# Hybrid block of spatial gating, sparse attention and memory attention

A Trainium2 kernel in Tile, and a series of changes to it. Each change is traced through the code, then its result is given.

The kernel normalises 512 tokens of width 2048 and a 256-row memory, then runs three gated branches: memory attention, top-128 sparse attention and spatial gating. Their sum goes through `w_out` and is added to x. Weights stream through SP DMAs into `raw`, are split into high and low F32R parts by ScalarE and VectorE, and feed TensorE in three-term products that accumulate in four `acc` PSUM banks. Smaller work (norms, rope, attention, gating) is written as generators in a deque, and `pump` interleaves their steps with the weight loops by a cost budget, while `finish` drains the deque through one generator before its results are needed. Large SBUF tiles share seven `b8` slots and scratch tiles share four `s2` slots; semaphores derived from each tile's reads and writes order the engines.

## The inputs

The reference program's inputs, by name, type and shape:

~~~text
x: float32 [1, 512, 2048]
mem: float32 [1, 256, 2048]
positions: int32 [1, 512]
norm_gain: float32 [1, 2048]
w_in: float32 [1, 2048, 14928]
gmlp_ln_gain: float32 [1, 1024]
gmlp_ln_bias: float32 [1, 1024]
spatial_w: float32 [1, 8, 128, 128]
spatial_b: float32 [1, 8, 128]
w_branch_a: float32 [1, 1024, 2048]
q_norm_gain: float32 [1, 128]
k_norm_gain: float32 [1, 128]
idx_k_ln_gain: float32 [1, 64]
idx_k_ln_bias: float32 [1, 64]
w_branch_b: float32 [1, 1024, 2048]
mem_norm_gain: float32 [1, 2048]
w_mem_kv: float32 [1, 2048, 2048]
mem_q_norm_gain: float32 [1, 256]
mem_k_norm_gain: float32 [1, 256]
w_branch_m: float32 [1, 1024, 2048]
w_out: float32 [1, 2048, 2048]
~~~

## The kernel

This version passes the check below.

~~~python
from collections import deque
from contextlib import ExitStack
import concourse.bass as bass
import concourse.tile as tile
from concourse import mybir
from concourse.masks import make_identity
from concourse._compat import with_exitstack
F32 = mybir.dt.float32
F32R = mybir.dt.float32r
BF16 = mybir.dt.bfloat16
I32 = mybir.dt.int32
AF = mybir.ActivationFunctionType
OP = mybir.AluOpType
AX = mybir.AxisListType
P = 128
D = 2048
T = 512
NT = T // P
KT = D // P
MEM = 256
EPS = 1e-6
TOPK = 128
FILL = -3.0e38
NEG = -1.0e30
O_AU, O_AV, O_AZ = 0, 1024, 2048
O_BQ, O_BK = 3072, 4096
O_BZ = 4608
O_IQ, O_IK = 5632, 6656
O_MQ, O_MZ = 6736, 7760
O_GA, O_GB, O_GM = 8784, 10832, 12880
D_IN = 14928
INV_FREQ = [
    1.0, 0.44036659598350525, 0.1939227432012558, 0.08539710193872452,
    0.03760603070259094, 0.016560440883040428, 0.007292664609849453, 0.0032114461064338684,
    0.0014142135623842478, 0.0006227724370546639, 0.00027424818836152554, 0.00012076973507646471,
    5.3182957344688475e-05, 2.34199997066753e-05, 1.0313385246263351e-05, 4.541670477919979e-06,
]
@with_exitstack
def hybrid_block(ctx: ExitStack, tc: tile.TileContext, a, out):
    nc = tc.nc
    V, S, G, PE, SP = nc.vector, nc.scalar, nc.gpsimd, nc.tensor, nc.sync
    pool = lambda name, bufs, **k: ctx.enter_context(tc.tile_pool(name=name, bufs=bufs, **k))
    const = pool("const", 1)
    hpool = pool("hpool", 1)
    ypool = pool("ypool", 1)
    wpool = pool("wpool", 3)
    big = pool("big", 7)
    mid = pool("mid", 4)
    tiny = pool("tiny", 4)
    ps_acc = pool("ps_acc", 4, space=bass.MemoryType.PSUM)
    ps_aux = pool("ps_aux", 4, space=bass.MemoryType.PSUM)
    dram = pool("dram", 1, space=bass.MemoryType.DRAM)
    def big8(shape, dt=F32):
        return big.tile(shape, dt, tag="b8", name="b8", padded_shape=[P, 2048] if len(shape) == 2 else None)
    def mid2(shape, dt=F32):
        return mid.tile(shape, dt, tag="s2", name="s2")
    def acc_bank():
        return ps_acc.tile([P, 512], F32, tag="acc", name="acc")
    def aux_bank():
        return ps_aux.tile([P, 512], F32, tag="aux", name="aux")
    tasks = deque()
    def submit(gen):
        tasks.append(gen)
        return gen
    credit = [0]
    def pump(budget):
        credit[0] += budget
        while credit[0] > 0 and tasks:
            try:
                credit[0] -= next(tasks[0])
            except StopIteration:
                tasks.popleft()
        if not tasks:
            credit[0] = 0
    def finish(gen):
        while gen in tasks:
            credit[0] = 0
            pump(1)
    ident = const.tile([P, P], F32, name="ident")
    make_identity(nc, ident)
    def row_bcast(name, src, n, eng=G):
        t = const.tile([P, n], F32, name=name)
        eng.dma_start(t, src.partition_broadcast(P) if src.ndim == 1 else src.to_broadcast([P, n]))
        return t
    CK = 2
    def split(hi, lo, src):
        S.copy(hi, src)
        V.tensor_tensor(lo, src, hi.bitcast(F32), op=OP.subtract)
    def chunks(w, c0, width, ktiles, with_load=None):
        wv = w.rearrange("(k p) c -> p k c", p=P)
        for k0 in range(0, ktiles, CK):
            raw = wpool.tile([P, CK, 512], F32, tag="raw", name="raw")
            if with_load:
                with_load(k0)
            for kk in range(CK) if with_load and k0 == 0 else (slice(0, CK),):
                k = k0 + kk if kk in range(CK) else slice(k0, k0 + CK)
                SP.dma_start(raw[:, kk, :width], wv[:, k, c0:c0 + width])
            for kk in range(CK):
                hi = wpool.tile([P, 512], F32R, tag="whi", name="whi", bufs=4)
                lo = wpool.tile([P, 512], F32R, tag="wlo", name="wlo", bufs=4)
                split(hi[:, :width], lo[:, :width], raw[:, kk, :width])
                yield k0 + kk, hi, lo
    def three(ps, lh, ll, rh, rl, first, last):
        PE.matmul(ps, lhsT=lh, rhs=rh, start=first, stop=False)
        PE.matmul(ps, lhsT=lh, rhs=rl, start=False, stop=False)
        PE.matmul(ps, lhsT=ll, rhs=rh, start=False, stop=last)
    def token_major(w, c0, act, ktiles, toks, width=512, budget=1900, make=None, with_load=None):
        ah, al = act
        ps = [acc_bank() for _ in toks]
        for k, hi, lo in chunks(w, c0, width, ktiles, with_load):
            if make:
                make(k)
            for i, t in enumerate(toks):
                ts = slice(t * P, (t + 1) * P)
                three(ps[i][:, :width], ah[:, k, ts], al[:, k, ts], hi[:, :width], lo[:, :width],
                      k == 0, k == ktiles - 1)
            pump(budget)
        return ps
    def feature_major(w, c0, act, ktiles, width=512, budget=1900):
        ah, al = act
        fs = [(f, min(P, width - f)) for f in range(0, width, P)]
        ps = [acc_bank() for _ in fs]
        for k, hi, lo in chunks(w, c0, width, ktiles):
            for i, (f, m) in enumerate(fs):
                PE.matmul(ps[i][:m], lhsT=hi[:, f:f + m], rhs=ah[:, k, :], start=(k == 0), stop=False)
                PE.matmul(ps[i][:m], lhsT=hi[:, f:f + m], rhs=al[:, k, :], start=False, stop=False)
                PE.matmul(ps[i][:m], lhsT=lo[:, f:f + m], rhs=ah[:, k, :], start=False, stop=(k == ktiles - 1))
            pump(budget)
        return ps
    def staggered(items, *stages):
        states = [list(it) for it in items]
        for i in range(len(states) + len(stages) - 1):
            for n in (0, *range(len(stages) - 1, 0, -1)):
                if 0 <= i - n < len(states):
                    yield stages[n](*states[i - n])
    def rstd(sums, n, scale, wide=False):
        if wide:
            t, r, u = mid2([P, n]), mid2([P, n]), mid2([P, n])
        else:
            t, r, u = (tiny.tile([P, n], F32, name=m, bufs=2) for m in ("rs_t", "rs_r", "rs_u"))
        V.tensor_scalar(t, sums, scale, EPS, op0=OP.mult, op1=OP.add)
        S.activation(u, t, AF.Sqrt)
        V.reciprocal(r, u)
        V.tensor_tensor(u, r, r, op=OP.mult)
        V.tensor_tensor(u, u, t, op=OP.mult)
        V.tensor_scalar(u, u, -0.5, 1.5, op0=OP.mult, op1=OP.add)
        V.tensor_tensor(r, r, u, op=OP.mult)
        return r
    mTh = ypool.tile([P, KT, MEM], F32R, tag="yh", name="mTh")
    mTl = ypool.tile([P, KT, MEM], F32R, tag="yl", name="mTl")
    hTh = hpool.tile([P, KT, T], F32R, tag="hh", name="hTh")
    hTl = hpool.tile([P, KT, T], F32R, tag="hl", name="hTl")
    hT = (hTh, hTl)
    w_in = a["w_in"]
    ones = const.tile([P, P], F32, name="ones")
    V.memset(ones, 1.0)
    mem_g = const.tile([P, KT], F32, name="mem_g")
    S.dma_start(mem_g, a["mem_norm_gain"])
    x_g = const.tile([P, KT], F32, name="x_g")
    S.dma_start(x_g, a["norm_gain"])
    score_all = const.tile([P, 9 * P], F32, name="score")
    mem_sq = score_all[:, :MEM]
    G.memset(mem_sq, 0.0)
    mem_raw = [big8([P, KT // 2, MEM]) for _ in range(2)]
    def mem_load(k):
        SP.dma_start(mem_raw[k // 8][:, k % 8:k % 8 + CK, :], a["mem"][:, k:k + CK, :])
    def mem_tile(k):
        m = mem_raw[k // 8][:, k % 8, :]
        S.activation(mTh[:, k, :], m, AF.Copy, scale=mem_g[:, k:k + 1])
        V.scalar_tensor_tensor(mTl[:, k, :], m, mem_g[:, k:k + 1], mTh[:, k, :].bitcast(F32),
                               op0=OP.mult, op1=OP.subtract)
        sq = mid2([P, MEM])
        G.tensor_tensor(sq, m, m, op=OP.mult)
        G.tensor_tensor(mem_sq, mem_sq, sq, op=OP.add)
    x_rb = []
    xs = []
    def x_norm():
        xs.extend(big8([P, 4, T]) for _ in range(4))
        acc = mid2([P, T])
        for k in range(KT):
            x = xs[k // 4][:, k % 4, :]
            if k % 2 == 0:
                SP.dma_start(xs[k // 4][:, k % 4:k % 4 + 2, :], a["xT"][:, k:k + 2, :])
            sq = mid2([P, T]) if k else acc
            G.tensor_tensor(sq, x, x, op=OP.mult)
            if k:
                G.tensor_tensor(acc, acc, sq, op=OP.add)
            yield 1000
        ss = aux_bank()
        PE.matmul(ss, lhsT=ones, rhs=acc, start=True, stop=True)
        x_rb.append(rstd(ss, T, 1.0 / D, wide=True))
    def x_tile(k):
        x = xs[k // 4][:, k % 4, :]
        V.scalar_tensor_tensor(x, x, x_g[:, k:k + 1], x_rb[0], op0=OP.mult, op1=OP.mult)
        split(hTh[:, k, :], hTl[:, k, :], x)
    inv = const.tile([P, 16], F32, name="inv")
    cc = const.tile([P, NT, 32], F32, name="cc")
    sn = const.tile([P, NT, 32], F32, name="sn")
    cc8 = const.tile([P, NT, 16], F32, name="cc8")
    sn8 = const.tile([P, NT, 16], F32, name="sn8")
    def rope_tables():
        import numpy as np
        for i, f in enumerate(INV_FREQ):
            G.memset(inv[:, i:i + 1], float(np.float32(f)))
        pos_i = const.tile([P, NT], I32, name="pos_i")
        SP.dma_start(pos_i, a["positions"].rearrange("b (t p) -> p (b t)", p=P), allow_slow_non_contiguous=True)
        pos = const.tile([P, NT], F32, name="pos")
        V.tensor_copy(pos, pos_i)
        ang = const.tile([P, NT, 16], F32, name="ang")
        kq = const.tile([P, NT, 16], F32, name="kq")
        V.tensor_tensor(ang, pos[:, :, None].to_broadcast([P, NT, 16]),
                        inv[:, None, :].to_broadcast([P, NT, 16]), op=OP.mult)
        for s in (20, 10, 0):
            whole = 2 * np.pi * 2.0 ** s
            c1 = np.floor(whole / 2.0 ** (s - 9)) * 2.0 ** (s - 9)
            c2 = np.floor((whole - c1) / 2.0 ** (s - 21)) * 2.0 ** (s - 21)
            c3 = whole - c1 - c2
            V.tensor_scalar(kq, ang, float(np.float32(1.0 / whole)), 12582912.0, op0=OP.mult, op1=OP.add)
            V.tensor_scalar(kq, kq, -12582912.0, None, op0=OP.add)
            for c in (c1, c2, c3):
                V.scalar_tensor_tensor(ang, kq, -float(c), ang, op0=OP.mult, op1=OP.add)
        V.tensor_scalar(ang, ang, 3.1415925, -3.1415925, op0=OP.min, op1=OP.max)
        S.activation(sn[:, :, 16:32], ang, AF.Sin)
        S.activation(kq, ang, AF.Sin, scale=0.5)
        yield 2500
        V.tensor_tensor(kq, kq, kq, op=OP.mult)
        V.tensor_scalar(cc[:, :, 0:16], kq, -2.0, 1.0, op0=OP.mult, op1=OP.add)
        V.tensor_copy(cc[:, :, 16:32], cc[:, :, 0:16])
        V.tensor_scalar(sn[:, :, 0:16], sn[:, :, 16:32], -1.0, None, op0=OP.mult)
        for d8, d in ((cc8, cc), (sn8, sn)):
            V.tensor_copy(d8.rearrange("p t (a i) -> p t a i", a=2),
                          d.rearrange("p t (a i two) -> p t a i two", a=2, two=2)[:, :, :, :, 0])
    def rope(q, c, s, half, toks):
        n, h = q.shape[1], q.shape[2]
        sh = [P, n, h, half]
        tmp = mid2([P, n, h, 2 * half])
        bc = lambda x, lo: x[:, toks, None, lo:lo + half].to_broadcast(sh)
        V.tensor_tensor(tmp[:, :, :, 0:half], q[:, :, :, half:2 * half], bc(s, 0), op=OP.mult)
        V.tensor_tensor(tmp[:, :, :, half:], q[:, :, :, 0:half], bc(s, half), op=OP.mult)
        for o in (0, half):
            V.tensor_tensor(q[:, :, :, o:o + half], q[:, :, :, o:o + half], bc(c, o), op=OP.mult)
        V.tensor_tensor(q[:, :, :, 0:2 * half], q[:, :, :, 0:2 * half], tmp, op=OP.add)
    def head_norm(q, gain):
        n, h, d = q.shape[1:]
        ss = tiny.tile([P, n * h], F32, name="hn_ss")
        for i in range(n):
            sq = mid2([P, h, d])
            S.activation(sq, q[:, i], AF.Square)
            V.tensor_reduce(ss[:, i * h:(i + 1) * h], sq, axis=AX.X, op=OP.add)
            yield 700
        r = rstd(ss, n * h, 1.0 / d)
        yield 800
        for i in range(n):
            V.tensor_tensor(q[:, i], q[:, i], r[:, i * h:(i + 1) * h, None].to_broadcast([P, h, d]), op=OP.mult)
            V.tensor_tensor(q[:, i], q[:, i], gain[:, None, :].to_broadcast([P, h, d]), op=OP.mult)
            yield 1200
    km = big8([P, 2, 1024])
    vm = big8([P, 2, 1024])
    mT = (mTh, mTl)
    w_kv = a["w_mem_kv"]
    mem_r = []
    def mem_scales():
        pt = aux_bank()
        for m in range(2):
            PE.matmul(pt[:, m:m + 1], lhsT=mem_sq[:, m * P:(m + 1) * P], rhs=ones[:, 0:1], start=True, stop=True)
        mem_r.append(rstd(pt[:, 0:2], 2, 1.0 / D))
        yield 500
    def mem_out(cg, ps):
        dst = km if cg < 2 else vm
        for m in range(2):
            S.activation(dst[:, m, (cg % 2) * 512:(cg % 2 + 1) * 512], ps[m], AF.Copy, scale=mem_r[0][:, m:m + 1])
        yield 100
    for cg in range(4):
        ps = token_major(w_kv, cg * 512, mT, KT, (0, 1), budget=600, make=None if cg else mem_tile,
                         with_load=None if cg else mem_load)
        if cg == 0:
            qg = row_bcast("qg", a["q_norm_gain"], P)
            kg = row_bcast("kg", a["k_norm_gain"], P)
            mqg = row_bcast("mqg", a["mem_q_norm_gain"], 256)
            mkg = row_bcast("mkg", a["mem_k_norm_gain"], 256)
            ikg = row_bcast("ikg", a["idx_k_ln_gain"], 64)
            ikb = row_bcast("ikb", a["idx_k_ln_bias"], 64)
            submit(mem_scales())
            submit(mem_out(cg, ps))
            x_norm = submit(x_norm())
        else:
            for _ in mem_out(cg, ps):
                pass
    kmT = big8([P, 8, MEM])
    def mem_keys():
        q = km.rearrange("p m (h d) -> p m h d", d=256)
        for m in range(2):
            yield from head_norm(q[:, m].rearrange("p (a h) d -> p a h d", a=2), mkg)
        for hd in range(0, 8, 2):
            pt = aux_bank().rearrange("p (a b) -> p a b", b=MEM)
            for j in range(2):
                for m in range(2):
                    PE.transpose(pt[:, j, m * P:(m + 1) * P], km[:, m, (hd + j) * P:(hd + j + 1) * P], ident)
            V.tensor_copy(kmT[:, hd:hd + 2, :], pt)
            yield 700
    finish(x_norm)
    ikh = const.tile([P, T], F32R, name="ikh")
    ikl = const.tile([P, T], F32R, name="ikl")
    iw = const.tile([P, NT, 16], F32, name="iw")
    bias_all = const.tile([P, 10 * P], BF16, name="bias")
    SC_AT = (None, 0, 2 * P, 5 * P)
    def packed(t, b, lead=0):
        o = 0 if b == 0 else SC_AT[b] + lead
        return t[:, o:o + (b + 1) * P]
    score = [None] + [packed(score_all, b) for b in range(1, NT)]
    bias = [packed(bias_all, b, P) for b in range(NT)]
    ik80 = mid2([80, T])
    def idx_keys():
        pt = aux_bank().rearrange("p (a b) -> p a b", b=P)
        for t in range(NT):
            PE.transpose(pt[:, t, :80], ik80[:, t * P:(t + 1) * P], ident[:80, :80])
        kx = mid2([P, NT, P])
        V.tensor_scalar(iw, pt[:, :, 64:80], 0.03125, None, op0=OP.mult)
        V.tensor_copy(kx[:, :, 0:64], pt[:, :, 0:64])
        yield 500
        x = kx[:, :, 0:64]
        st = tiny.tile([P, NT], F32, name="ik_s")
        sq = mid2([P, NT, 64])
        V.tensor_reduce(st, x, axis=AX.X, op=OP.add)
        V.tensor_scalar(st, st, 1.0 / 64, None, op0=OP.mult)
        V.tensor_tensor(x, x, st[:, :, None].to_broadcast([P, NT, 64]), op=OP.subtract)
        V.tensor_tensor(sq, x, x, op=OP.mult)
        V.tensor_reduce(st, sq, axis=AX.X, op=OP.add)
        yield 1300
        r = rstd(st, NT, 1.0 / 64)
        V.tensor_tensor(x, x, r[:, :, None].to_broadcast([P, NT, 64]), op=OP.mult)
        V.tensor_tensor(x, x, ikg[:, None, :].to_broadcast([P, NT, 64]), op=OP.mult)
        V.tensor_tensor(x, x, ikb[:, None, :].to_broadcast([P, NT, 64]), op=OP.add)
        rope(kx[:, :, None, 0:64], cc8, sn8, 8, slice(0, NT))
        V.tensor_copy(kx[:, :, 64:128], x)
        yield 2500
        pt = aux_bank()
        for t in range(NT):
            PE.transpose(pt[:, t * P:(t + 1) * P], kx[:, t, :], ident)
        split(ikh, ikl, pt)
        yield 600
    def idx_queries(g, q):
        rope(q.rearrange("p t (h d) -> p t h d", d=64), cc8, sn8, 8, slice(1, NT))
        yield 1500
        for half in range(2):
            qs = big8([P, 3, 4, 2, 64])
            src = q[:, :, half * 256:(half + 1) * 256].rearrange("p t (h d) -> p t h d", d=64)
            for t in range(3):
                S.copy(qs[:, t, :, 0, :].bitcast(F32R), src[:, t])
                V.tensor_tensor(qs[:, t, :, 1, :].bitcast(F32R), src[:, t], qs[:, t, :, 0, :], op=OP.subtract)
            yield 1200
            qT = big8([P, 4, 3 * P], F32R)
            for hh in range(4):
                pt = aux_bank()
                for t in range(3):
                    PE.transpose(pt[:, t * P:(t + 1) * P], qs[:, t, hh].rearrange("p a d -> p (a d)"), ident)
                V.tensor_copy(qT[:, hh, :], pt[:, :3 * P])
                yield 600
            for b in range(1, NT):
                n = (b + 1) * P
                sc = score[b]
                for hh in range(4):
                    h = g * 8 + half * 4 + hh
                    pl = aux_bank()
                    qb = qT[:, hh, (b - 1) * P:b * P]
                    PE.matmul(pl[:, :n], lhsT=qb, rhs=ikh[:, :n], start=True, stop=False)
                    PE.matmul(pl[:, :n], lhsT=qb, rhs=ikl[:, :n], start=False, stop=True)
                    rel = mid2([P, T])
                    S.activation(rel[:, :n], pl[:, :n], AF.Relu)
                    w = iw[:, b, h:h + 1]
                    if h == 0:
                        V.tensor_scalar(sc, rel[:, :n], w, None, op0=OP.mult)
                    else:
                        V.scalar_tensor_tensor(sc, rel[:, :n], w, sc, op0=OP.mult, op1=OP.add)
                    yield 600
    submit(rope_tables())
    for g in range(2):
        ps = token_major(w_in, O_IQ + g * 512, hT, KT, (1, 2, 3), make=None if g else x_tile, budget=1200 if g else 300)
        q = big8([P, 3, 512])
        for i in range(3):
            S.copy(q[:, i, :], ps[i])
        if g == 0:
            ik = feature_major(w_in, O_IK, hT, KT, width=80, budget=300)[0]
            S.copy(ik80, ik[:80])
            submit(idx_keys())
            mem_k = submit(mem_keys())
        submit(idx_queries(g, q))
    def causal(ap):
        G.affine_select(out=ap, in_=ap, pattern=[[-1, P]], compare_op=OP.is_ge, fill=NEG, base=0,
                        channel_multiplier=1)
    def top_k():
        G.memset(bias[0], 0.0)
        causal(bias[0])
        m8 = const.tile([P, 3, 8], F32, name="m8")
        for b in range(1, NT):
            d = score[b][:, b * P:(b + 1) * P]
            G.affine_select(out=d, in_=d, pattern=[[-1, P]], compare_op=OP.is_ge, fill=FILL, base=0,
                            channel_multiplier=1)
        yield 100
        for r in range(TOPK // 8):
            for b in range(1, NT):
                V.max(m8[:, b - 1, :], score[b])
                V.match_replace(score[b], m8[:, b - 1, :], score[b], FILL)
                yield 2.1 * P * (b + 1) + 150
        for b in range(1, NT):
            V.tensor_scalar(bias[b], score[b], FILL, NEG, op0=OP.not_equal, op1=OP.mult)
            causal(bias[b][:, b * P:(b + 1) * P])
            yield 500
    topk = submit(top_k())
    part = dram.tile([P, KT, T], F32, name="part")
    merged = {}
    def merge(w_branch, gcol, y, made, first, last):
        for cg in range(4):
            ps = feature_major(w_in, gcol + cg * 512, hT, KT)
            sg = big8([P, 4, T])
            for f in range(4):
                S.activation(sg[:, f, :], ps[f], AF.Sigmoid)
            finish(made)
            if not first:
                acc = big8([P, 4, T])
                G.dma_start(acc, part[:, cg * 4:cg * 4 + 4, :])
            ps = feature_major(w_branch, cg * 512, y, 8)
            for f in range(4):
                V.tensor_tensor(sg[:, f, :], sg[:, f, :], ps[f], op=OP.mult)
                if not first:
                    V.tensor_tensor(acc[:, f, :], acc[:, f, :], sg[:, f, :], op=OP.add)
            if last:
                merged[cg] = acc
            else:
                G.dma_start(part[:, cg * 4:cg * 4 + 4, :], sg if first else acc)
    def new_y():
        return (ypool.tile([P, 8, T], F32R, tag="yh", name="yh"), ypool.tile([P, 8, T], F32R, tag="yl", name="yl"))
    mem_qT = {}
    def mem_queries(g, q):
        yield from head_norm(q.rearrange("p t (h d) -> p t h d", d=256), mqg)
        qT = mem_qT[g] = big8([P, 4, T])
        for hd in range(4):
            pt = aux_bank()
            for t in range(NT):
                PE.transpose(pt[:, t * P:(t + 1) * P], q[:, t, hd * P:(hd + 1) * P], ident)
            S.copy(qT[:, hd, :], pt)
            yield 300
    def mem_attention(g, zs, y):
        qT = mem_qT[g]
        pT = big8([P, 4, T])
        sc = 256.0 ** -0.5
        prs = {}
        def weights(t):
            pl = aux_bank().rearrange("p (h m) -> p h m", m=MEM)
            for h in range(2):
                for dk in range(2):
                    PE.matmul(pl[:, h, :], lhsT=qT[:, 2 * h + dk, t * P:(t + 1) * P],
                              rhs=kmT[:, (2 * g + h) * 2 + dk, :], start=(dk == 0), stop=(dk == 1))
            st = tiny.tile([P, 3, 2], F32, name="ma_st")
            V.tensor_reduce(st[:, 0, :], pl, axis=AX.X, op=OP.max)
            V.tensor_scalar(st[:, 0, :], st[:, 0, :], -sc, None, op0=OP.mult)
            pr = prs[t] = mid2([P, 2, MEM])
            for h in range(2):
                S.activation(pr[:, h, :], pl[:, h, :], AF.Exp, bias=st[:, 0, h:h + 1], scale=sc,
                             accum_out=st[:, 1, h:h + 1])
            V.reciprocal(st[:, 2, :], st[:, 1, :])
            V.tensor_tensor(pr, pr, st[:, 2, :, None].to_broadcast([P, 2, MEM]), op=OP.mult)
            return 1400
        def turn(t):
            pr = prs.pop(t)
            pt = aux_bank().rearrange("p (a b) -> p a b", b=P)
            for j in range(4):
                PE.transpose(pt[:, j, :], pr[:, j // 2, (j % 2) * P:(j % 2 + 1) * P], ident)
            S.copy(pT[:, :, t * P:(t + 1) * P], pt)
            return 300
        yield from staggered([(t,) for t in range(NT)], weights, turn)
        for h in range(2):
            for dk in range(2):
                po = aux_bank()
                c = (2 * g + h) * 256 + dk * P
                for m in range(2):
                    PE.matmul(po, lhsT=vm[:, m, c:c + P], rhs=pT[:, 2 * h + m, :], start=(m == 0), stop=(m == 1))
                o = mid2([P, T])
                V.tensor_tensor(o, po, zs[:, 2 * h + dk, :], op=OP.mult)
                f = (2 * g + h) * 2 + dk
                split(y[0][:, f, :], y[1][:, f, :], o)
                yield 1300
    finish(mem_k)
    y = new_y()
    for g in range(2):
        ps = token_major(w_in, O_MQ + g * 512, hT, KT, range(NT))
        q = big8([P, NT, 512])
        for t in range(NT):
            S.copy(q[:, t, :], ps[t])
        submit(mem_queries(g, q))
        ps = feature_major(w_in, O_MZ + g * 512, hT, KT)
        zs = big8([P, 4, T])
        for f in range(4):
            S.activation(zs[:, f, :], ps[f], AF.Silu)
        last = submit(mem_attention(g, zs, y))
    merge(a["w_branch_m"], O_GM, y, last, True, False)
    ps = token_major(w_in, O_BK, hT, KT, range(NT))
    k_raw = big8([P, NT, 256])
    kTx = big8([P, 2, 2, T], F32R)
    vx = big8([P, 2, NT, 256], F32R)
    for t in range(NT):
        S.copy(k_raw[:, t, :], ps[t][:, 0:256])
        split(vx[:, 0, t, :], vx[:, 1, t, :], ps[t][:, 256:512])
    def turned(pair, src, c0):
        pt = aux_bank()
        for t in range(NT):
            PE.transpose(pt[:, t * P:(t + 1) * P], src[:, t, c0:c0 + P], ident)
        split(pair[0], pair[1], pt)
    def keys():
        k = k_raw.rearrange("p t (h d) -> p t h d", d=P)
        yield from head_norm(k, kg)
        rope(k, cc, sn, 16, slice(0, NT))
        yield 900
        for h in range(2):
            turned((kTx[:, 0, h, :], kTx[:, 1, h, :]), k_raw, h * P)
            yield 700
    submit(keys())
    def sparse_queries(q):
        qh = q.rearrange("p t (h d) -> p t h d", d=P)
        yield from head_norm(qh, qg)
        rope(qh, cc, sn, 16, slice(0, NT))
        yield 1800
    def sparse_attention(n, q, zs, y):
        for h0 in range(0, 4, 2):
            qT = big8([P, 2, 2, T], F32R)
            for h in range(2):
                turned((qT[:, 0, h, :], qT[:, 1, h, :]), q, (h0 + h) * P)
                yield 700
            pT = big8([P, 2, NT, 2, P], F32R)
            prs = {}
            def weights(b, h):
                w = (b + 1) * P
                wide = max(w, 256)
                pl = aux_bank()
                bs = slice(b * P, (b + 1) * P)
                three(pl[:, :wide], qT[:, 0, h, bs], qT[:, 1, h, bs], kTx[:, 0, n, :wide], kTx[:, 1, n, :wide],
                      True, True)
                pr = prs[b, h] = mid2([P, T])
                st = tiny.tile([P, 4], F32, name="sa_st")
                V.tensor_tensor_reduce(pr[:, :w], pl[:, :w], bias[b], scale=P ** -0.5, scalar=FILL,
                                       op0=OP.add, op1=OP.max, accum_out=st[:, 0:1])
                V.tensor_scalar(st[:, 1:2], st[:, 0:1], -1.0, None, op0=OP.mult)
                S.activation(pr[:, :w], pr[:, :w], AF.Exp, bias=st[:, 1:2], accum_out=st[:, 2:3])
                V.reciprocal(st[:, 3:4], st[:, 2:3])
                V.tensor_scalar(pr[:, :w], pr[:, :w], st[:, 3:4], None, op0=OP.mult)
                return 1.6 * w + 300
            def turn(b, h):
                pr = prs.pop((b, h))
                pt = aux_bank().rearrange("p (a c) -> p a c", c=P)
                for j in range(b + 1):
                    PE.transpose(pt[:, j, :], pr[:, j * P:(j + 1) * P], ident)
                split(pT[:, 0, :b + 1, h, :], pT[:, 1, :b + 1, h, :], pt[:, :b + 1, :])
                return 1.1 * (b + 1) * P + 70
            def values(b, h):
                if h == 0:
                    return 0
                po = aux_bank()[:, 0:256]
                vc = slice(n * P, (n + 1) * P)
                for j in range(b + 1):
                    three(po, vx[:, 0, j, vc], vx[:, 1, j, vc], pT[:, 0, j], pT[:, 1, j], j == 0, j == b)
                o = mid2([P, 2, P])
                f = slice(4 * n + h0, 4 * n + h0 + 2)
                bs = slice(b * P, (b + 1) * P)
                V.tensor_tensor(o, po.rearrange("p (h c) -> p h c", c=P), zs[:, h0:h0 + 2, bs], op=OP.mult)
                split(y[0][:, f, bs], y[1][:, f, bs], o)
                return 700
            yield from staggered([(b, h) for b in range(NT) for h in range(2)], weights, turn, values)
    finish(topk)
    y = new_y()
    for n in range(2):
        ps = token_major(w_in, O_BQ + n * 512, hT, KT, range(NT))
        q = big8([P, NT, 512])
        for t in range(NT):
            S.copy(q[:, t, :], ps[t])
        submit(sparse_queries(q))
        ps = feature_major(w_in, O_BZ + n * 512, hT, KT)
        zs = big8([P, 4, T])
        for f in range(4):
            S.activation(zs[:, f, :], ps[f], AF.Silu)
        last = submit(sparse_attention(n, q, zs, y))
    merge(a["w_branch_b"], O_GB, y, last, False, False)
    v = [None, None]
    for g in range(2):
        ps = token_major(w_in, O_AV + g * 512, hT, KT, range(NT))
        v[g] = big8([P, NT, 512])
        for t in range(NT):
            S.activation(v[g][:, t, :], ps[t], AF.Gelu_apprx_tanh)
    lnp = big8([P, 2, 1024])
    G.dma_start(lnp[:, 0, :], a["gmlp_ln_gain"].partition_broadcast(P))
    G.dma_start(lnp[:, 1, :], a["gmlp_ln_bias"].partition_broadcast(P))
    wsb = big8([P, 2, 1024])
    G.dma_start(wsb[:, 1, :], a["spatial_b"].rearrange("g t -> (g t)").partition_broadcast(P))
    wsT = wsb[:, 0, :].rearrange("p (g t) -> p g t", t=P)
    SP.dma_start(wsT, a["spatial_w"])
    G.affine_select(out=wsT, in_=wsT, pattern=[[0, 8], [1, P]], compare_op=OP.is_ge, fill=0.0, base=0,
                    channel_multiplier=-1)
    def gating_values():
        for t in range(NT):
            bs = tiny.tile([P, 2, 6], F32, name="bn_s")
            mv = tiny.tile([P, 2], F32, name="bn_a")
            for g in range(2):
                V.bn_stats(bs[:, g, :], v[g][:, t, :])
            V.bn_aggr(mv, bs)
            r = rstd(mv[:, 1:2], 1, 1.0)
            for g in range(2):
                x = v[g][:, t, :]
                c = slice(g * 512, (g + 1) * 512)
                V.tensor_scalar(x, x, mv[:, 0:1], r, op0=OP.subtract, op1=OP.mult)
                V.tensor_tensor(x, x, lnp[:, 0, c], op=OP.mult)
                V.tensor_tensor(x, x, lnp[:, 1, c], op=OP.add)
            yield 5000
    def gating(g2, u, y):
        for j in range(4):
            g = g2 * 4 + j
            pg = aux_bank()
            for c in range(NT):
                PE.matmul(pg[:, c * P:(c + 1) * P], lhsT=v[g2][:, c, j * P:(j + 1) * P], rhs=wsT[:, g, :],
                          start=True, stop=True)
            o = mid2([P, NT, P])
            V.tensor_tensor(o, pg.rearrange("p (c t) -> p c t", t=P),
                            wsb[:, 1, None, g * P:(g + 1) * P].to_broadcast([P, NT, P]), op=OP.add)
            o = o.rearrange("p c t -> p (c t)")
            V.tensor_tensor(o, o, u[:, j, :], op=OP.mult)
            split(y[0][:, g, :], y[1][:, g, :], o)
            yield 2500
    submit(gating_values())
    y = new_y()
    for g in range(2):
        ps = feature_major(w_in, O_AU + g * 512, hT, KT)
        u = big8([P, 4, T])
        for f in range(4):
            S.activation(u[:, f, :], ps[f], AF.Gelu_apprx_tanh)
        ps = feature_major(w_in, O_AZ + g * 512, hT, KT)
        for f in range(4):
            z = mid2([P, T])
            S.activation(z, ps[f], AF.Silu)
            V.tensor_tensor(u[:, f, :], u[:, f, :], z, op=OP.mult)
        last = submit(gating(g, u, y))
    merge(a["w_branch_a"], O_GA, y, last, False, True)
    gh = hpool.tile([P, KT, T], F32R, tag="hh", name="gh")
    gl = hpool.tile([P, KT, T], F32R, tag="hl", name="gl")
    for cg in range(4):
        for f in range(4):
            split(gh[:, cg * 4 + f, :], gl[:, cg * 4 + f, :], merged[cg][:, f, :])
    for cg in range(4):
        cs = slice(cg * 512, (cg + 1) * 512)
        ps = token_major(a["w_out"], cg * 512, (gh, gl), KT, range(NT))
        for t in range(NT):
            xr = mid2([P, 512])
            G.dma_start(xr, a["x"][t * P:(t + 1) * P, cs])
            V.tensor_tensor(xr, xr, ps[t], op=OP.add)
            (SP if cg == 3 else G).dma_start(out[t * P:(t + 1) * P, cs], xr)
_INS = ["x", "mem", "positions", "norm_gain", "w_in", "gmlp_ln_gain", "gmlp_ln_bias", "spatial_w", "spatial_b",
        "w_branch_a", "q_norm_gain", "k_norm_gain", "idx_k_ln_gain", "idx_k_ln_bias", "w_branch_b",
        "mem_norm_gain", "w_mem_kv", "mem_q_norm_gain", "mem_k_norm_gain", "w_branch_m", "w_out"]
def laid_out(inputs):
    import numpy as np
    arrays = {n: np.asarray(inputs[n]) if n == "positions" else np.asarray(inputs[n])[0] for n in _INS}
    tiles_first = lambda m: m.T.reshape(KT, P, -1).transpose(1, 0, 2)
    arrays["xT"] = tiles_first(arrays["x"])
    arrays["mem"] = tiles_first(arrays["mem"])
    for n in ("norm_gain", "mem_norm_gain"):
        arrays[n] = arrays[n].reshape(KT, P).T
    arrays["spatial_w"] = arrays["spatial_w"].transpose(2, 0, 1)
    return {n: np.ascontiguousarray(arr) for n, arr in arrays.items()}
def kernel(**inputs):
    import concourse.bacc as bacc
    from concourse.bass_utils import run_bass_kernel_spmd
    nc = bacc.Bacc("TRN2", target_bir_lowering=False, num_devices=1)
    arrays = laid_out(inputs)
    args = {n: nc.dram_tensor(n, arr.shape, mybir.dt.from_np(arr.dtype), kind="ExternalInput").ap()
            for n, arr in arrays.items()}
    out = nc.dram_tensor("out", (T, D), F32, kind="ExternalOutput").ap()
    with tile.TileContext(nc) as tc:
        hybrid_block(tc, args, out)
    r = run_bass_kernel_spmd(nc, [arrays], core_ids=[0])
    return r.results[0]["out"][None]
~~~

## The check

Each version is built for the chip and then run in the instruction-level simulator with its race detector on. The run must end, and the outputs must be finite and agree with the reference within bounds. A version can fail by a data race (a PSUM bank conflict among them), a semaphore race, a deadlock, NaN or inf, wrong values, a read of memory that it has not written, or a refusal by the build. The simulator fills memory that was never written with NaN and refuses most reads of bytes that still belong to an earlier tile. Tile gives a tile its slot at its first write; tiles of one tag take their slots in the order in which the code first writes them, while other ready work may be reordered; a deadlock over slots is found when the kernel is built.

## Change 1, to the kernel above

~~~diff
--- before.py
+++ after.py
@@ -92,9 +92,7 @@
             raw = wpool.tile([P, CK, 512], F32, tag="raw", name="raw")
             if with_load:
                 with_load(k0)
-            for kk in range(CK) if with_load and k0 == 0 else (slice(0, CK),):
-                k = k0 + kk if kk in range(CK) else slice(k0, k0 + CK)
-                SP.dma_start(raw[:, kk, :width], wv[:, k, c0:c0 + width])
+            SP.dma_start(raw[:, :, :width], wv[:, k0:k0 + CK, c0:c0 + width])
             for kk in range(CK):
                 hi = wpool.tile([P, 512], F32R, tag="whi", name="whi", bufs=4)
                 lo = wpool.tile([P, 512], F32R, tag="wlo", name="wlo", bufs=4)
@@ -181,9 +179,11 @@
             x = xs[k // 4][:, k % 4, :]
             if k % 2 == 0:
                 SP.dma_start(xs[k // 4][:, k % 4:k % 4 + 2, :], a["xT"][:, k:k + 2, :])
-            sq = mid2([P, T]) if k else acc
-            G.tensor_tensor(sq, x, x, op=OP.mult)
-            if k:
+            if k == 0:
+                S.activation(acc, x, AF.Square)
+            else:
+                sq = mid2([P, T])
+                S.activation(sq, x, AF.Square)
                 G.tensor_tensor(acc, acc, sq, op=OP.add)
             yield 1000
         ss = aux_bank()
@@ -258,18 +258,6 @@
     vm = big8([P, 2, 1024])
     mT = (mTh, mTl)
     w_kv = a["w_mem_kv"]
-    mem_r = []
-    def mem_scales():
-        pt = aux_bank()
-        for m in range(2):
-            PE.matmul(pt[:, m:m + 1], lhsT=mem_sq[:, m * P:(m + 1) * P], rhs=ones[:, 0:1], start=True, stop=True)
-        mem_r.append(rstd(pt[:, 0:2], 2, 1.0 / D))
-        yield 500
-    def mem_out(cg, ps):
-        dst = km if cg < 2 else vm
-        for m in range(2):
-            S.activation(dst[:, m, (cg % 2) * 512:(cg % 2 + 1) * 512], ps[m], AF.Copy, scale=mem_r[0][:, m:m + 1])
-        yield 100
     for cg in range(4):
         ps = token_major(w_kv, cg * 512, mT, KT, (0, 1), budget=600, make=None if cg else mem_tile,
                          with_load=None if cg else mem_load)
@@ -280,12 +268,14 @@
             mkg = row_bcast("mkg", a["mem_k_norm_gain"], 256)
             ikg = row_bcast("ikg", a["idx_k_ln_gain"], 64)
             ikb = row_bcast("ikb", a["idx_k_ln_bias"], 64)
-            submit(mem_scales())
-            submit(mem_out(cg, ps))
+            pt = aux_bank()
+            for m in range(2):
+                PE.matmul(pt[:, m:m + 1], lhsT=mem_sq[:, m * P:(m + 1) * P], rhs=ones[:, 0:1], start=True, stop=True)
+            mem_r = rstd(pt[:, 0:2], 2, 1.0 / D)
             x_norm = submit(x_norm())
-        else:
-            for _ in mem_out(cg, ps):
-                pass
+        dst = km if cg < 2 else vm
+        for m in range(2):
+            S.activation(dst[:, m, (cg % 2) * 512:(cg % 2 + 1) * 512], ps[m], AF.Copy, scale=mem_r[:, m:m + 1])
     kmT = big8([P, 8, MEM])
     def mem_keys():
         q = km.rearrange("p m (h d) -> p m h d", d=256)
@@ -649,7 +639,7 @@
             xr = mid2([P, 512])
             G.dma_start(xr, a["x"][t * P:(t + 1) * P, cs])
             V.tensor_tensor(xr, xr, ps[t], op=OP.add)
-            (SP if cg == 3 else G).dma_start(out[t * P:(t + 1) * P, cs], xr)
+            G.dma_start(out[t * P:(t + 1) * P, cs], xr)
 _INS = ["x", "mem", "positions", "norm_gain", "w_in", "gmlp_ln_gain", "gmlp_ln_bias", "spatial_w", "spatial_b",
         "w_branch_a", "q_norm_gain", "k_norm_gain", "idx_k_ln_gain", "idx_k_ln_bias", "w_branch_b",
         "mem_norm_gain", "w_mem_kv", "mem_q_norm_gain", "mem_k_norm_gain", "w_branch_m", "w_out"]
~~~

The change loads each `raw` pair with one DMA, squares x on ScalarE, computes `mem_r` and the memory evacuations inline instead of as tasks, and stores every output from GpSimd. Two things are to be checked: whether `mem_r` keeps its `tiny` slot until the last group's evacuation reads it, and whether `km`, `xs` and `vm` can each get a `b8` slot in first-write order.

`rstd(pt[:, 0:2], 2, 1.0 / D)` takes the narrow branch, so `mem_r` is an `rs_r` tile, a name with `bufs=2`, filled by that one call after group 0. The only other `rstd` issued before group 3 is evacuated ends `x_norm`; it passes `wide=True` and allocates from `s2`. The next `rs_r` tile belongs to `idx_keys`, submitted after the loop. All four groups therefore scale by an intact `mem_r`.

Tag `b8` has seven slots. The two `mem_raw` tiles are written first, and `km` third, by group 0's inline evacuation, which stands before any step of `x_norm`. Each group pumps 16 × 600 = 9600 against 1000 per x tile, so ten x tiles are issued in group 1 and six in group 2. The four `xs` tiles fill slots four to seven. `vm` is the eighth first write, at the end of group 2; `mem_raw[0]` was last read by `mem_tile(7)` in group 0, so a slot comes free from earlier work alone.

The single DMA covers the same `k0:k0 + CK` rows, and `acc` gets its first square before any add. Every value and slot is in place.

Verdict: it passes the check.

Result: the version passed the check.

## Change 2, to the kernel above

~~~diff
--- before.py
+++ after.py
@@ -174,20 +174,23 @@
         G.tensor_tensor(mem_sq, mem_sq, sq, op=OP.add)
     x_rb = []
     xs = []
-    def x_norm():
+    x_sum = []
+    def x_squares():
         xs.extend(big8([P, 4, T]) for _ in range(4))
         acc = mid2([P, T])
+        x_sum.append(acc)
         for k in range(KT):
             x = xs[k // 4][:, k % 4, :]
             if k % 2 == 0:
                 SP.dma_start(xs[k // 4][:, k % 4:k % 4 + 2, :], a["xT"][:, k:k + 2, :])
             sq = mid2([P, T]) if k else acc
-            G.tensor_tensor(sq, x, x, op=OP.mult)
+            V.tensor_tensor(sq, x, x, op=OP.mult)
             if k:
-                G.tensor_tensor(acc, acc, sq, op=OP.add)
-            yield 1000
+                V.tensor_tensor(acc, acc, sq, op=OP.add)
+            yield 1200
+    def x_scale():
         ss = aux_bank()
-        PE.matmul(ss, lhsT=ones, rhs=acc, start=True, stop=True)
+        PE.matmul(ss, lhsT=ones, rhs=x_sum[0], start=True, stop=True)
         x_rb.append(rstd(ss, T, 1.0 / D, wide=True))
     def x_tile(k):
         x = xs[k // 4][:, k % 4, :]
@@ -270,8 +273,12 @@
         for m in range(2):
             S.activation(dst[:, m, (cg % 2) * 512:(cg % 2 + 1) * 512], ps[m], AF.Copy, scale=mem_r[0][:, m:m + 1])
         yield 100
+    def late_scale(k):
+        if k == 8:
+            finish(x_sq)
+            x_scale()
     for cg in range(4):
-        ps = token_major(w_kv, cg * 512, mT, KT, (0, 1), budget=600, make=None if cg else mem_tile,
+        ps = token_major(w_kv, cg * 512, mT, KT, (0, 1), budget=700, make={0: mem_tile, 3: late_scale}.get(cg),
                          with_load=None if cg else mem_load)
         if cg == 0:
             qg = row_bcast("qg", a["q_norm_gain"], P)
@@ -282,7 +289,7 @@
             ikb = row_bcast("ikb", a["idx_k_ln_bias"], 64)
             submit(mem_scales())
             submit(mem_out(cg, ps))
-            x_norm = submit(x_norm())
+            x_sq = submit(x_squares())
         else:
             for _ in mem_out(cg, ps):
                 pass
@@ -298,7 +305,6 @@
                     PE.transpose(pt[:, j, m * P:(m + 1) * P], km[:, m, (hd + j) * P:(hd + j + 1) * P], ident)
             V.tensor_copy(kmT[:, hd:hd + 2, :], pt)
             yield 700
-    finish(x_norm)
     ikh = const.tile([P, T], F32R, name="ikh")
     ikl = const.tile([P, T], F32R, name="ikl")
     iw = const.tile([P, NT, 16], F32, name="iw")
@@ -550,10 +556,8 @@
                 for j in range(b + 1):
                     PE.transpose(pt[:, j, :], pr[:, j * P:(j + 1) * P], ident)
                 split(pT[:, 0, :b + 1, h, :], pT[:, 1, :b + 1, h, :], pt[:, :b + 1, :])
-                return 1.1 * (b + 1) * P + 70
-            def values(b, h):
                 if h == 0:
-                    return 0
+                    return 1.1 * (b + 1) * P + 70
                 po = aux_bank()[:, 0:256]
                 vc = slice(n * P, (n + 1) * P)
                 for j in range(b + 1):
@@ -563,8 +567,8 @@
                 bs = slice(b * P, (b + 1) * P)
                 V.tensor_tensor(o, po.rearrange("p (h c) -> p h c", c=P), zs[:, h0:h0 + 2, bs], op=OP.mult)
                 split(y[0][:, f, bs], y[1][:, f, bs], o)
-                return 700
-            yield from staggered([(b, h) for b in range(NT) for h in range(2)], weights, turn, values)
+                return 1.1 * (b + 1) * P + 750
+            yield from staggered([(b, h) for b in range(NT) for h in range(2)], weights, turn)
     finish(topk)
     y = new_y()
     for n in range(2):
@@ -649,7 +653,7 @@
             xr = mid2([P, 512])
             G.dma_start(xr, a["x"][t * P:(t + 1) * P, cs])
             V.tensor_tensor(xr, xr, ps[t], op=OP.add)
-            (SP if cg == 3 else G).dma_start(out[t * P:(t + 1) * P, cs], xr)
+            G.dma_start(out[t * P:(t + 1) * P, cs], xr)
 _INS = ["x", "mem", "positions", "norm_gain", "w_in", "gmlp_ln_gain", "gmlp_ln_bias", "spatial_w", "spatial_b",
         "w_branch_a", "q_norm_gain", "k_norm_gain", "idx_k_ln_gain", "idx_k_ln_bias", "w_branch_b",
         "mem_norm_gain", "w_mem_kv", "mem_q_norm_gain", "mem_k_norm_gain", "w_branch_m", "w_out"]
~~~

The change splits `x_norm` into `x_squares` and an `x_scale` called midway through the last memory group, moves the squares to VectorE, and folds `values` into `turn`. Two things are to be checked: whether `x_sum[0]` holds all sixteen squares when `x_scale` reads it, and whether both heads' halves of `pT` belong to block `b` when the value matmuls read them.

`x_squares` writes `acc` with the first square and adds fifteen more. Its steps cost 1200, after 600 for `mem_scales` and `mem_out`, so 19800 in all; groups 1 and 2 pump 32 × 700 = 22400. The sixteenth step is thus issued in group 2, and `late_scale` at `k == 8` of group 3 still calls `finish(x_sq)` before `x_scale()`. The `s2` slot of `acc` stays taken until the `ones` matmul reads it; `t`, `u` and `r` then need three more, four in total. That matmul has its own `aux` bank. The Trainium skill's page "PSUM — Partial Sum Buffer" limits a start flag's clearing to the bank written, so the open `acc` groups keep their sums.

With two stages, step i runs `weights` on item i and `turn` on item i-1, where item 2b+h is `(b, h)`. `turn(b, 0)` writes the h=0 half in step 2b+1. `turn(b, 1)` writes the h=1 half in step 2b+2 and then issues the value matmuls over `pT[:, 0, j]` and `pT[:, 1, j]`. `turn(b + 1, 0)` comes in step 2b+3, so both halves belong to block b.

Verdict: it passes the check.

Result: the version passed the check.

## Change 3, on top of change 1

~~~diff
--- before.py
+++ after.py
@@ -128,9 +128,9 @@
     def staggered(items, *stages):
         states = [list(it) for it in items]
         for i in range(len(states) + len(stages) - 1):
-            for n in (0, *range(len(stages) - 1, 0, -1)):
+            for n, stage in enumerate(stages):
                 if 0 <= i - n < len(states):
-                    yield stages[n](*states[i - n])
+                    yield stage(*states[i - n])
     def rstd(sums, n, scale, wide=False):
         if wide:
             t, r, u = mid2([P, n]), mid2([P, n]), mid2([P, n])
~~~

The change makes `staggered` run its stages in listed order within each step, so `turn` now precedes `values` in `sparse_attention`. Two things are to be checked: whether `values(b, 1)` reads `pT` before a later block's `turn` writes the same columns, and whether the `pr` and `o` tiles live at once fit the four `s2` slots.

`pT` is `big8([P, 2, NT, 2, P], F32R)`: high or low, key block j, head h, query column. It has no index for the query block, so `turn(b, h)` writes `pT[:, 0, :b + 1, h, :]` and its low twin over those of earlier blocks. `values(b, 1)` reads both heads through `pT[:, 0, j]` and `pT[:, 1, j]`. Item 2b+h is `(b, h)`, so `values(b, 1)` falls in step 2b+3, the step in which `turn` handles item 2b+2, which is `(b + 1, 0)`. `enumerate(stages)` issues that `turn` before that `values`.

The h=0 half for j = 0 to b is therefore replaced by block b+1's weights before block b uses it, and the tracked dependency makes the matmul wait for exactly that overwrite. The first head of every pair comes out wrong for blocks 0, 1 and 2, rows 0 to 383; block 3 has no later `turn`.

In `s2`, `pr` of items i and i-1 plus one `o` make three tiles for four slots, so nothing blocks. The kernel ends normally, and the corrupted head outputs pass through `w_branch_b` and `w_out` into the result as wrong values.

Verdict: it gives wrong values.

Result: the version gave wrong values.

~~~text
output 0 (1, 512, 2048): relative error 1.700e-01 (under 2e-2 is asked for); farthest at (0, 315, 1917): 247.12998962402344 for 397.3408508300781
~~~

## Change 4, on top of change 2

~~~diff
--- before.py
+++ after.py
@@ -556,8 +556,10 @@
                 for j in range(b + 1):
                     PE.transpose(pt[:, j, :], pr[:, j * P:(j + 1) * P], ident)
                 split(pT[:, 0, :b + 1, h, :], pT[:, 1, :b + 1, h, :], pt[:, :b + 1, :])
+                return 1.1 * (b + 1) * P + 70
+            def values(b, h):
                 if h == 0:
-                    return 1.1 * (b + 1) * P + 70
+                    return 0
                 po = aux_bank()[:, 0:256]
                 vc = slice(n * P, (n + 1) * P)
                 for j in range(b + 1):
@@ -567,8 +569,8 @@
                 bs = slice(b * P, (b + 1) * P)
                 V.tensor_tensor(o, po.rearrange("p (h c) -> p h c", c=P), zs[:, h0:h0 + 2, bs], op=OP.mult)
                 split(y[0][:, f, bs], y[1][:, f, bs], o)
-                return 1.1 * (b + 1) * P + 750
-            yield from staggered([(b, h) for b in range(NT) for h in range(2)], weights, turn)
+                return 700
+            yield from staggered([(b, h) for b in range(NT) for h in range(2)], weights, turn, values)
     finish(topk)
     y = new_y()
     for n in range(2):
@@ -653,7 +655,7 @@
             xr = mid2([P, 512])
             G.dma_start(xr, a["x"][t * P:(t + 1) * P, cs])
             V.tensor_tensor(xr, xr, ps[t], op=OP.add)
-            G.dma_start(out[t * P:(t + 1) * P, cs], xr)
+            (SP if cg == 3 else G).dma_start(out[t * P:(t + 1) * P, cs], xr)
 _INS = ["x", "mem", "positions", "norm_gain", "w_in", "gmlp_ln_gain", "gmlp_ln_bias", "spatial_w", "spatial_b",
         "w_branch_a", "q_norm_gain", "k_norm_gain", "idx_k_ln_gain", "idx_k_ln_bias", "w_branch_b",
         "mem_norm_gain", "w_mem_kv", "mem_q_norm_gain", "mem_k_norm_gain", "w_branch_m", "w_out"]
~~~

The change separates `values` from `turn` again as a third stage of `staggered` in `sparse_attention`, and issues the last column group's output stores from SP. Two things are to be checked: whether `values(b, 1)` reads `pT` before `turn` for the next block overwrites it, and whether the `pr` and `o` tiles live across three stages fit the four `s2` slots.

`staggered` takes its stages in the order `(0, *range(len(stages) - 1, 0, -1))`, which for three stages is 0, 2, 1. Step i thus issues `weights` on item i, `values` on item i-2 and `turn` on item i-1, with item 2b+h being `(b, h)`. `values(b, 1)` falls in step 2b+3, where `turn` handles `(b + 1, 0)`, and `values` is issued first. The two halves it reads were written by `turn(b, 0)` in step 2b+1 and `turn(b, 1)` in step 2b+2. The next `turn` overwrites `pT` only after the value matmuls have read it. With eight items there are ten steps, so `values(3, 1)` runs in the last.

When `values` writes `o`, `pr` of items i and i-1 are live; that of item i-2 was popped and read by `turn` one step earlier. Three tiles meet four `s2` slots, and each claim waits only on earlier work.

An `xr` store from SP reads its tile after VectorE's add, and the slot is held until that store has finished. Changing the issuing engine alters no data.

Verdict: it passes the check.

Result: the version passed the check.
